# A change to a kernel

A Trainium2 kernel in Tile. Each change is traced through the code before it is run; then its result is given, and at the end why.

## The inputs

From the reference program:

~~~python
D_MODEL = 1024
BATCH = 1
SEQ = 256
DEPTH = 2
GRID_W = 64
CTX_LEN = 256
EPS = 1e-6
N_DIR = 2
D_CONV = D_MODEL // 4
D_MLSTM = D_MODEL // 2
D_LRU = D_MODEL // 4
D_MIX = D_CONV + D_MLSTM + D_LRU
CONV_WIDTH = 31
MLSTM_HEADS = 4
MLSTM_HD = D_MLSTM // MLSTM_HEADS
MLSTM_CHUNK = 128
LRU_HEADS = 4
LRU_BW = D_LRU // LRU_HEADS
LRU_CONV_WIDTH = 4
LRU_C = 8.0
SPLITS = (D_CONV, D_CONV, D_MLSTM, D_MLSTM, D_MLSTM, D_MLSTM,
          N_DIR * MLSTM_HEADS, N_DIR * MLSTM_HEADS, D_LRU, D_LRU)
IN_COLS = sum(SPLITS)
N_GROUPS = 4
EXPERTS_PER_GROUP = 4
N_EXPERTS = N_GROUPS * EXPERTS_PER_GROUP
TOP_K = 2
D_EXPERT = 512
kernel_name = 'hybrid_conv_mlstm_rglru_hmoe_dit'
~~~

The reference program's inputs, by name, type and shape:

~~~text
x: float32 [1, 256, 1024]
c: float32 [1, 1024]
ctx: float32 [1, 256, 1024]
c_ctx: float32 [1024]
w_mod: float32 [2, 1024, 6144]
b_mod: float32 [2, 6144]
norm1_g: float32 [2, 1024]
norm2_g: float32 [2, 1024]
w_in: float32 [2, 1024, 3088]
conv_w: float32 [2, 31, 256]
conv_b: float32 [2, 256]
conv_ln_g: float32 [2, 256]
conv_ln_b: float32 [2, 256]
mlstm_b_i: float32 [2, 2, 4]
mlstm_b_f: float32 [2, 2, 4]
mlstm_norm_g: float32 [2, 512]
lru_conv_w: float32 [2, 2, 4, 256]
lru_conv_b: float32 [2, 2, 256]
lru_w_a: float32 [2, 2, 4, 64, 64]
lru_b_a: float32 [2, 2, 256]
lru_w_x: float32 [2, 2, 4, 64, 64]
lru_b_x: float32 [2, 2, 256]
lru_lambda: float32 [2, 2, 256]
w_out: float32 [2, 1024, 1024]
w_rg: float32 [2, 1024, 4]
b_rg: float32 [2, 4]
w_re: float32 [2, 1024, 16]
b_re: float32 [2, 16]
w_gate: float32 [2, 16, 1024, 512]
w_up: float32 [2, 16, 1024, 512]
w_down: float32 [2, 16, 512, 1024]
final_g: float32 [1024]
~~~

## The kernel

This version passes the check below. Parts that the changes do not touch are left out, as marked.

~~~python
from contextlib import ExitStack
import concourse.bass as bass
import concourse.tile as tile
from concourse import mybir
from concourse._compat import with_exitstack
F32 = mybir.dt.float32
F32R = mybir.dt.float32r
I32 = mybir.dt.int32
AF = mybir.ActivationFunctionType
OP = mybir.AluOpType
AX = mybir.AxisListType
P = 128
D = 1024
KC = 8
NE = 16
EPS = 1e-6
BIG = 1e30
DH = 128
NTAP = 31
C_IDENT, C_MB0, C_MB1, C_TRI0, C_TRI1, C_STRICT, C_IOTA = [128 * i for i in range(7)]
C_MISC = 128 * 7
NCONST = C_MISC + 32
RING = 7
OVER = 3
NPE = 1
BP = (2, 3)
ENGS = [mybir.EngineType.PE, mybir.EngineType.Activation, mybir.EngineType.DVE]
RING2 = (2, 4)
START = {mybir.EngineType.Activation, mybir.EngineType.DVE, mybir.EngineType.Pool, mybir.EngineType.SP}
LOE = ((0, 1), (0, 1), (0, 1), (0, 1))
ORDER = [4 * g + j for j in range(4) for g in (0, 2, 1, 3)]
@with_exitstack
def hybrid_kernel(ctx, tc, x, c, cx, c_ctx, w_mod, b_mod, norm1_g, norm2_g, w_in, conv_w, conv_b, conv_ln_g,
# ... lines 34 to 37 left out
    V, S, G, T = nc.vector, nc.scalar, nc.gpsimd, nc.tensor
    keep = ctx.enter_context(tc.tile_pool(name="keep", bufs=1))
    ring = ctx.enter_context(tc.tile_pool(name="ring", bufs=RING))
    dram = ctx.enter_context(tc.tile_pool(name="dram", bufs=1, space=bass.MemoryType.DRAM))
    box = {}
    def show(name, ap):
        if dbg is not None and name in dbg:
            nc.sync.dma_start(dbg[name], ap)
    Yd = dram.tile([NE - NPE, P, D], F32, name="Yd", tag="Yd")
    cnt = [0]
    def bank(shape=(P, 512)):
        cnt[0] += 1
        return box["ps"].tile(list(shape), F32, tag="ps", name=f"ps{cnt[0]}", bufs=box["nps"])
    def kt(shape, dt=F32, name=None, tag=None, bufs=1):
        return keep.tile(list(shape), dt, name=name, tag=tag or name, bufs=bufs)
    blob = kt([P, NCONST], name="blob")
    nc.sync.dma_start(blob[:, 0:P], consts[:, 0:P])
    ident = blob[:, C_IDENT:C_IDENT + P]
# ... lines 56 to 64 left out
    def halves(a):
        return a[0].rearrange("(i p) d -> p i d", p=P)
    def hload(a, name, tag, pool=None):
        t = (pool or keep).tile([P, 2, D], F32, name=name, tag=tag, bufs=1)
        nc.sync.dma_start(t, halves(a))
        return t
    def pair(tag, name, dt=F32):
        return [kt([P, 4, 512], dt, name=f"{name}{h}", tag=f"{tag}{h}") for h in "ab"]
# ... lines 73 to 75 left out
    def rows(a, s, **kw):
        return a.rearrange(s, **kw)
# ... lines 78 to 90 left out
    rts = []
    def load_rows(gi, eng):
        rt = box["rows"][:, gi]
        o = 0
        for name, ap in groups[gi]:
            n = ap.shape[0]
            eng.dma_start(rt[o:o + n, :], ap)
            col[name] = (gi, o, n)
            o += n
        rts.append((rt, o))
    def columns(gi):
        rt, o = rts[gi]
        pc = kt([P, o], name=f"pc{gi}")
        ps = bank()
        T.transpose(ps[:, :o], rt[:o, :], ident[:o, :o])
        V.tensor_copy(pc, ps[:, :o])
        for name, _ in groups[gi]:
            _, o0, n = col[name]
            col[name] = pc[:, o0:o0 + n]
    cS = kt([P, KC, 32], name="cS")
    V.memset(cS, 0.0)
    cwh = kt([P, 2 * NTAP * 2], name="cwh")
# ... lines 113 to 115 left out
    def first_columns():
        columns(0)
        S.activation(cS[:, :, 0], col["c"], AF.Silu)
        S.activation(cS[:, :, 1], col["cc"], AF.Silu)
    def other_columns():
        for gi in (2, 3):
            columns(gi)
        V.tensor_scalar(cwh, col["cw"], 0.5, None, op0=OP.mult)
        for name, t in halfs.items():
            V.tensor_scalar(t, col[name], 0.5, None, op0=OP.mult)
        lam = col["lam"]
        lsp = kt([P, 8], name="lsp")
        lt = kt([P, 8], name="lt")
        V.tensor_scalar(lt, lam, -1.0, 0.0, op0=OP.mult, op1=OP.max)
        V.scalar_tensor_tensor(lsp, lam, -1.0, lam, op0=OP.mult, op1=OP.min)
        S.activation(lsp, lsp, AF.Exp)
        S.activation(lsp, lsp, AF.Ln, bias=onec)
        V.tensor_tensor(lsp, lsp, lt, op=OP.add)
        V.tensor_scalar(scol, lsp, -4.0, None, op0=OP.mult)
        V.tensor_scalar(snh, lsp, 2.0, None, op0=OP.mult)
    bif, brt = [], []
    def load_biases():
        for l in range(2):
            t = kt([P, 16], name=f"bif{l}")
            nc.gpsimd.dma_start(t[:, 0:8], mlstm_b_i[l].rearrange("d h -> (d h)").partition_broadcast(P))
            nc.gpsimd.dma_start(t[:, 8:16], mlstm_b_f[l].rearrange("d h -> (d h)").partition_broadcast(P))
            bif.append(t)
            t = kt([P, 20], name=f"brt{l}")
            nc.gpsimd.dma_start(t[:, 0:4], b_rg[l].partition_broadcast(P))
            nc.gpsimd.dma_start(t[:, 4:20], b_re[l].partition_broadcast(P))
            brt.append(t)
    modc = [kt([P, 48, 2], name=f"modc{l}") for l in range(2)]
    s1 = [kt([P, KC, 2], name=f"s1_{l}") for l in range(2)]
    s2 = [kt([P, KC, 2], name=f"s2_{l}") for l in range(2)]
    wn = [0]
    def wtile(src, shape, pool=None):
        wn[0] += 1
        t = (pool or ring).tile(list(shape), F32, tag="w", name=f"w{wn[0]}")
        nc.sync.dma_start(t, src)
        return t
    def split(eng, hi, lo, raw):
        S.copy(hi, raw)
        eng.tensor_tensor(lo, raw, hi.bitcast(F32), op=OP.subtract)
    def wpair(w, a):
        raw = wcols(w, a)
        wn[0] += 1
        return raw, *[ring.tile([P, KC, 256], F32R, tag="w", name=f"w{wn[0]}{p}") for p in "hl"]
    def whalf(raw, hi, lo, hf):
        sl = slice(4 * hf, 4 * hf + 4)
        split((V, G)[hf], hi[:, sl], lo[:, sl], raw[:, sl])
    def wsplit(w, a):
        r = wpair(w, a)
        for hf in range(2):
            whalf(*r, hf)
        return r[1:]
    def wcols(w, a, n=256):
        return wtile(w[:, a:a + n].rearrange("(k p) f -> p k f", p=P), [P, KC, n])
    def mod_ld(l, q):
        return [wcols(w_mod[l], q * 512 + hf * 256) for hf in range(2)]
    def mod_mm(l, q, tmp, ws=None):
        ps = bank()
        for hf in range(2):
            w = ws[hf] if ws else wcols(w_mod[l], q * 512 + hf * 256)
            for k in range(KC):
                j = k % 4
                T.matmul(ps[32 * j:32 * j + 32, hf * 256:hf * 256 + 256], cS[:, k, :], w[:, k, :],
                         start=(k < 4), stop=(k >= 4))
        mp = tmp.tile([P, 512], F32, tag="t2", name=f"mp{l}_{q}")
        S.copy(mp, ps)
        return mp
    def mod_fin(l, q, mp):
        ps2 = bank([P, 4, P])
        for f in range(4):
            T.transpose(ps2[:, f, :], mp[:, f * P:f * P + P], ident)
        mc = modc[l][:, 4 * q:4 * q + 4, :]
        V.tensor_reduce(mc, ps2.rearrange("p f (j m) -> p f m j", m=32)[:, :, 0:2, :], axis=AX.X, op=OP.add)
        b = col[f"bm{l}"][:, 4 * q:4 * q + 4]
        V.tensor_tensor(mc, mc, b.unsqueeze(2).to_broadcast([P, 4, 2]), op=OP.add)
    def mod_pair(l, q, tmp):
        mod_fin(l, q, mod_mm(l, q, tmp))
    def mod_scale(dst, l, ch, g, a=0, b=KC):
        for m in range(2):
            V.scalar_tensor_tensor(dst[l][:, a:b, m], modc[l][:, 8 * ch + a:8 * ch + b, m], 1.0,
                                   col[g][:, 8 * l + a:8 * l + b], op0=OP.add, op1=OP.mult)
    def gate_rows(l, ch, pool, tag, ms, bufs=1):
        g = {}
        for m in ms:
            t = pool.tile([P, D], F32, tag=tag, name=f"gr{l}_{ch}_{m}", bufs=bufs)
            for hf in range(2):
                ps = bank()
                for f in range(4):
                    k = 8 * ch + 4 * hf + f
                    T.transpose(ps[:, f * P:f * P + P], modc[l][:, k, m:m + 1].to_broadcast([P, P]), ident)
                S.copy(t[:, hf * 512:hf * 512 + 512], ps)
            g[m] = t
        return g
    def rstd_of(h, ss, junk, sq=None):
        if sq is None:
            for i in range(2):
                S.activation(junk[i], h[:, i, :], AF.Square, accum_out=ss[:, 0, i:i + 1])
        else:
            V.tensor_reduce(ss[:, 0, :], sq, axis=AX.X, op=OP.add)
        V.tensor_scalar(ss[:, 1, :], ss[:, 0, :], 1.0 / D, EPS, op0=OP.mult, op1=OP.add)
        G.tensor_tensor(ss[:, 2, :], ss[:, 1, :], mhalf[:, 0:2], op=OP.pow)
        return ss[:, 2]
    def norm_nat(h, xs, r):
        for i in range(2):
            V.tensor_scalar(xs[i], h[i], r[:, i:i + 1], None, op0=OP.mult)
        return xs
    def norm_t(xs, kp):
        ps = bank([P, 2, 2, P])
        for kk in range(2):
            k = 2 * kp + kk
            for i in range(2):
                T.transpose(ps[:, kk, i, :], xs[i][:, k * P:k * P + P], ident)
        return ps
    def norm_ev(ps, kp, m, l, sc, ch, dst, lo, c0, perm, tmp, tag="t2", eng=None):
        k2 = slice(2 * (kp % 2), 2 * (kp % 2) + 2)
        d = dst[kp // 2][:, k2, c0:c0 + 256]
        if lo is not None:
            cnt[0] += 1
            raw = tmp.tile([P, 2, 256], F32, tag, f"un{cnt[0]}")
        srcs = [ps[:, kk].rearrange("p i t -> p (i t)") for kk in range(2)]
        if perm:
            srcs = [a.rearrange("p (r w) -> p r w", r=4) for a in srcs]
        def put(eng, t, kk):
            k = 2 * kp + kk
            o = t[:, kk].rearrange("p (w r) -> p r w", r=4) if perm else t[:, kk]
            if eng is S:
                S.activation(o, srcs[kk], AF.Identity, bias=modc[l][:, 8 * ch + k, m:m + 1],
                             scale=sc[l][:, k, m:m + 1])
            else:
                V.tensor_scalar(o, srcs[kk], sc[l][:, k, m:m + 1], modc[l][:, 8 * ch + k, m:m + 1],
                                op0=OP.mult, op1=OP.add)
        if lo is None:
            put(S, d, 0)
            put(V, d, 1)
        else:
            for e, t in ((S, d), (V, raw)):
                for kk in range(2):
                    put(e, t, kk)
        if lo is not None:
            (eng or V).tensor_tensor(lo[kp // 2][:, k2, c0:c0 + 256], raw, d.bitcast(F32), op=OP.subtract)
    def norm_T(xs, m, l, sc, ch, dst, lo, c0, perm, tmp):
        for kp in range(4):
            norm_ev(norm_t(xs, kp), kp, m, l, sc, ch, dst, lo, c0, perm, tmp, eng=(V, G)[LOE[kp][m]])
    def thin0(ps, w, srcs, n, ks):
        for si, src in enumerate(srcs):
            for k in ks:
                j = k % 4
                T.matmul(ps[32 * j:32 * j + 32, :n], w[:, k, :], src[k // 4][:, k % 4, :n],
                         start=(si == 0 and k < 4), stop=(si == len(srcs) - 1 and k >= 4))
    def thin1(w, srcs, nt, tmp, name, ps=None):
        n = nt * P
        if ps is None:
            ps = bank()
            thin0(ps, w, srcs, n, range(KC))
        sb = tmp.tile([P, 512], F32, tag="t2", name=f"{name}s")
        S.copy(sb[:, :n], ps[:, :n])
        return sb
    def thin2(sb, nt):
        ps2 = bank([P, 4, P])
        for i in range(nt):
            T.transpose(ps2[:, i, :], sb[:, i * P:i * P + P], ident)
        return ps2.rearrange("p i (j m) -> p i m j", m=32)[:, 0:nt]
    def mixer(l, hs, fill):
        last = l == 1
        nseq = 1 if last else 2
        NO = 256 * nseq
        nto = 2 * nseq
        with tc.tile_pool(name=f"mx{l}", bufs=1, reuse_waits="tile") as mx, \
                tc.tile_pool(name=f"mp{l}", bufs=1, space=bass.MemoryType.PSUM, reuse_waits="tile") as mps:
            box["ps"], box["nps"] = mps, 8
            NB = {"t2": 4, "t4": 4, "q4": 6, "sm": 4}
            class tmp:
                @staticmethod
                def tile(shape, dt, tag, name, bufs=None):
                    return mx.tile(list(shape), dt, tag=tag, name=name, bufs=bufs or NB[tag])
            def t4(name, shape):
                return tmp.tile(shape, F32, "t4", f"{name}{l}")
            def q4(name, shape):
                return tmp.tile(shape, F32, "q4", f"{name}{l}")
            def t2(name, shape=(P, 512)):
                return tmp.tile(shape, F32, "t2", f"{name}{l}")
            def sm(name, shape, dt=F32, tag=None):
                return mx.tile(list(shape), dt, name=f"{name}{l}", tag=tag or name)
            def pump(n=1):
                for _ in range(n):
                    late = box.pop("late", None)
                    if fill:
                        box["late"] = fill.pop(0)(tmp)
                    if late:
                        late()
            ngh = sm("ngh", [P, 512])
            def ld_ngh():
                nc.sync.dma_start(ngh, mlstm_norm_g[l].partition_broadcast(P))
            def half_ngh():
                V.tensor_scalar(ngh, ngh, 0.5, None, op0=OP.mult)
            def thin_w():
                w = sm("w16", [P, KC, 32])
                V.memset(w, 0.0)
                nc.sync.dma_start(w[:, :, 0:16], w_in[l, :, 2560:2576].rearrange("(k p) e -> p k e", p=P))
                return w
            if l == 0:
                mn = tc.manual_schedule(engines=START)
                mn.__enter__()
                box["rows"] = sm("rows", [P, 4, P], tag="D")
                load_rows(0, nc.scalar)
                load_rows(1, nc.scalar)
                nc.gpsimd.dma_start(blob[:, P:], consts[:, P:])
                for gi in (2, 3):
                    load_rows(gi, nc.gpsimd)
                load_biases()
                warm = sm("warm", [P, 1])
                S.activation(warm, onec, AF.Silu)
                mw = {0: mod_ld(0, 0)}
                xin = [hload(x, "xl", "hl"), hload(cx, "xc", "B", mx)]
                mw[2] = mod_ld(0, 2)
                w16 = thin_w()
                wx = wpair(w_in[l], 2576)
                for q in (1, 3):
                    mw[q] = mod_ld(0, q)
                ld_ngh()
                first_columns()
                uh = pair("uT", f"uh{l}", F32R)
                ul = pair("uL", f"ul{l}", F32R)
                xs, pss = [], {}
                def into(m):
                    h = xin[m]
                    x2 = [t4(f"xs{m}{i}", [P, D]) for i in range(2)]
                    xs.append(norm_nat([h[:, i, :] for i in range(2)], x2, rstd_of(h, sm(f"ss{m}", [P, 3, 2]), x2)))
                def turn(kps):
                    for m in range(2):
                        for kp in kps:
                            pss[kp, m] = norm_t(xs[m], kp)
                def ev(kps):
                    for kp in kps:
                        for m in range(2):
                            norm_ev(pss[kp, m], kp, m, l, s1, 0, uh, ul, 256 * m, False, tmp, "q4", (V, G)[m])
                mp0 = mod_mm(0, 0, tmp, mw[0])
                columns(1)
                mod_fin(0, 0, mp0)
                into(0)
                into(1)
                turn((0, 1))
                whalf(*wx, 0)
                mp2 = mod_mm(0, 2, tmp, mw[2])
                whalf(*wx, 1)
                mod_fin(0, 2, mp2)
                mod_scale(s1, 0, 1, "n1", 0, 4)
                w0 = [wx[1:]]
                ev((0, 1))
            else:
                uh, ul = box["u"]
                w16 = thin_w()
                w0 = box["w0"]
                ld_ngh()
                half_ngh()
            def U(u, k):
                return u[k // 4][:, k % 4, :]
            def zT(w, c0, n, ps=None, ks=range(KC), js=range(3)):
                if ps is None:
                    ps = bank()
                hi, lo = w
                for j in js:
                    a, b = ((hi, uh), (lo, uh), (hi, ul))[j]
                    for k in ks:
                        T.matmul(ps[:, :n], a[:, k, c0:c0 + P], U(b, k)[:, :n], start=(j == 0 and k == 0),
                                 stop=(j == 2 and k == KC - 1))
                return ps
            def znat(ws, i):
                ps = bank()
                for hp, (hi, lo) in enumerate(ws):
                    j = 0
                    for a, b in ((hi, uh), (lo, uh), (hi, ul)):
                        for k in range(KC):
                            T.matmul(ps[:, 256 * hp:256 * hp + 256], U(b, k)[:, i * P:i * P + P], a[:, k, :],
                                     start=(j == 0), stop=(j == 3 * KC - 1))
                            j += 1
                return ps
            u32 = [[t.bitcast(F32) for t in u] for u in (uh, ul)]
            gps, zps = None, [None] * 2
            if l == 0:
                gps, zps = bank(), [bank() for _ in range(2)]
                def z_part(ks, js):
                    for ch in range(2):
                        zT(w0[0], ch * P, 512, zps[ch], ks, js)
                lo4, hi4 = range(4), range(4, KC)
                z_part(lo4, (0, 1))
                mp1 = mod_mm(0, 1, tmp, mw[1])
                turn((2, 3))
                mod_fin(0, 1, mp1)
                mp3 = mod_mm(0, 3, tmp, mw[3])
                thin0(gps, w16, u32, 512, lo4)
                mod_fin(0, 3, mp3)
                mod_scale(s1, 0, 1, "n1", 4, KC)
                ev((2, 3))
                z_part(lo4, (2,))
                other_columns()
                half_ngh()
                z_part(hi4, (0, 1))
                thin0(gps, w16, u32, 512, hi4)
                z_part(hi4, (2,))
                mn.__exit__(None, None, None)
            bd = sm("bd", [P, 2, 2, 2, P])
            V.memset(bd, 0.0)
            for wi, w in enumerate((lru_w_a, lru_w_x)):
                for e in range(2):
                    for d in range(2):
                        nc.sync.dma_start(bd[64 * e:64 * e + 64, wi, d, :, 64 * e:64 * e + 64],
                                          w[l, d].rearrange("(q e) i o -> e i q o", e=2)[e])
            AB = sm("AB", [P, 4, 64])
# ... lines 428 to 433 left out
            LT = sm("LT", [64, 4])
# ... lines 435 to 442 left out
            def gates1():
                gt["s"] = thin1(w16, u32, 4, tmp, f"g{l}", gps)
            def gates2():
                pg = thin2(gt["s"], 4)
                V.tensor_reduce(ig, pg[:, :, 0:16, :], axis=AX.X, op=OP.add)
                V.tensor_tensor(ig, ig, bif[l][:, None, :].to_broadcast([P, 4, 16]), op=OP.add)
                V.tensor_scalar(fm, ig[:, :, 8:16], 0.0, None, op0=OP.min)
                V.scalar_tensor_tensor(fe, ig[:, :, 8:16], -1.0, ig[:, :, 8:16], op0=OP.mult, op1=OP.min)
                S.activation(fe, fe, AF.Exp)
                S.activation(fe, fe, AF.Ln, bias=onec)
                for d in range(2):
                    V.tensor_tensor(Lf[:, :, 32 * d:32 * d + 4], fm[:, :, 4 * d:4 * d + 4],
                                    fe[:, :, 4 * d:4 * d + 4], op=OP.subtract)
            def gates3():
                pb = bank([P, 4, 4, 4])
                for d in range(2):
                    T.matmul(pb[:, d], tri[d], Lf[:, :, 32 * d:32 * d + 4], start=True, stop=True)
                    T.matmul(pb[:, 2 + d], ones, Lf[:, :, 32 * d:32 * d + 4], start=True, stop=True)
                for d in range(2):
                    V.tensor_copy(Bn[:, :, 4 * d:4 * d + 4], pb[:, d])
                    V.tensor_copy(Tb[:, :, 4 * d:4 * d + 4], pb[:, 2 + d])
                    V.tensor_tensor(AB[:, :, 32 * d:32 * d + 4], ig[:, :, 4 * d:4 * d + 4],
                                    Bn[:, :, 4 * d:4 * d + 4], op=OP.subtract)
                plt = bank([64, 4, 2])
                for i in range(4):
                    T.matmul(plt[:, i, :], Lf[:, i, :], ones[:, 0:2], start=True, stop=True)
                V.tensor_copy(LT, plt[:, :, 0])
            def gates4():
                AT = t2("AT", (64, 4, P))
# ... lines 472 to 475 left out
                MT = t2("MT", (64, 4, P))
# ... lines 477 to 488 left out
            def gates5():
                pmn = bank([P, 4, 64])
                for i in range(4):
                    T.transpose(pmn[:, i, :], gt["MT"][:, i, :], ident[:64, :64])
                for d in range(2):
                    V.tensor_copy(Mn[:, :, 4 * d:4 * d + 4], pmn[:, :, 32 * d:32 * d + 4])
                V.tensor_tensor(emt, Mn, Bn, op=OP.add)
                S.activation(emt, emt, AF.Exp, scale=-1.0)
# ... lines 497 to 544 left out
            else:
                qT = kt([P, 4, 512], name=f"qT{l}", tag="hl")
            kT = sm("kT", [P, 4, 512], tag="B")
            def z_x(wx):
                gates1()
                for ch in range(2):
                    ps = zps[ch] or zT(wx, ch * P, 512)
                    S.copy(xp[:, ch, :, 3:259], ps.rearrange("p (s t) -> p s t", s=2))
                    if last or ch == 0:
                        (gates2, gates3)[ch]()
                    lru_taps(ch)
            def z_conv(wv, wg, between):
                for ch in range(2):
                    pg = zT(wg, ch * P, NO)
                    tg = t2(f"tg{ch}")
                    S.activation(tg[:, :NO], pg[:, :NO], AF.Tanh, scale=0.5)
                    between[2 * ch]()
                    pv = zT(wv, ch * P, NO)
                    V.scalar_tensor_tensor(cb[:, ch, :, 15:271], tg[:, :NO].rearrange("p (s t) -> p s t", t=256), 1.0,
                                           pv[:, :NO].rearrange("p (s t) -> p s t", t=256), op0=OP.add, op1=OP.mult)
                    between[2 * ch + 1]()
            def z_qk(off, dst, n, scl, between):
                for hp in range(2):
                    w = wsplit(w_in[l], off + 256 * hp)
                    for hh in range(2):
                        ps = zT(w, hh * P, n)
                        S.activation(dst[:, 2 * hp + hh, :n], ps[:, :n], AF.Copy, scale=scl)
                        between[2 * hp + hh]()
                    pump()
            def none():
                pass
            chain = (gates4, lambda: lru_scan(0), gates5, lambda: lru_scan(1))
            if last:
                z_conv(w0[0], w0[1], (none,) * 4)
                z_x(wsplit(w_in[l], 2576))
                z_qk(512, qT, NO, DH ** -0.5, chain)
            else:
                z_x(w0[0])
                chain = (gates3, *chain)
                z_conv(wsplit(w_in[l], 0), wsplit(w_in[l], 256), chain[:4])
                z_qk(512, qT, NO, DH ** -0.5, (chain[4], none, none, none))
            z_qk(1024, kT, 512, 1.0, (none,) * 4)
            for ch in range(2):
                for j in range(NTAP):
                    wcol = cwh[:, (l * NTAP + j) * 2 + ch:(l * NTAP + j) * 2 + ch + 1]
                    src = cb[:, ch, :, j:j + 256]
# ... lines 591 to 593 left out
                    else:
                        V.scalar_tensor_tensor(acc[:, ch], src, wcol, acc[:, ch], op0=OP.mult, op1=OP.add)
            wr = kt([P, KC, 32], name=f"wr{l}", tag="wr")
            G.memset(wr, 0.0)
            nc.sync.dma_start(wr[:, :, 0:4], w_rg[l].rearrange("(k p) e -> p k e", p=P))
            nc.sync.dma_start(wr[:, :, 4:20], w_re[l].rearrange("(k p) e -> p k e", p=P))
            box["wr"] = wr
            STs = {}
            def st_tile(i):
                pS = bank([P, 4, P])
                for hd in range(4):
                    T.matmul(pS[:, hd, :], kT[:, hd, i * P:i * P + P], qT[:, hd, i * P:i * P + P],
                             start=True, stop=True)
                STs[i] = tmp.tile([P, 4, P], F32, "st", f"st{l}_{i}", 2)
                S.copy(STs[i], pS)
# ... lines 609 to 615 left out
            def chunk_a(n):
                X2_, kw2, qs2 = (q4(f"{s}{n}", [P, 2, 4, P]) if ok else None
                                 for s, ok in (("X", not last or n >= 2), ("kw", n < 3),
                                               ("qs", n > 0 and (not last or n >= 2))))
                for d in range(2):
                    i = orders[d][n]
                    outp = (i < 2) or not last
                    pM = bank([P, 4, P])
                    for hd in range(4):
                        T.transpose(pM[:, hd, :], Mn[:, i, 4 * d + hd:4 * d + hd + 1].to_broadcast([P, P]), ident)
                    e = P - 1 if d == 0 else 0
                    nx = tmp.tile([P, 16], F32, "nx", f"nx{l}_{n}_{d}", 6)
# ... lines 628 to 644 left out
                    if outp:
                        X = X2_[:, d]
# ... lines 647 to 658 left out
            def chunk_b(n):
                for d in range(2):
                    i, outp, nx, kw, X, qs = ch_[n, d]
                    Cd = Cs[d]
                    if outp:
                        dn = tmp.tile([P, 8], F32, "dn", f"dn{l}_{n}_{d}", 4)
# ... lines 665 to 705 left out
            def v_tile(i):
                ps = znat(wvs, i)
                S.copy(va[:, i, :, 0:P], ps.rearrange("p (h e) -> p h e", h=4))
# ... lines 709 to 728 left out
            def ln_in():
                for i in range(nto):
                    ps = bank([P, 2, P])
                    for ch in range(2):
                        T.transpose(ps[:, ch, :], acc[:, ch].rearrange("p s t -> p (s t)")[:, i * P:i * P + P], ident)
                    flat = ps.rearrange("p c e -> p (c e)")
                    V.bn_stats(bst[:, i, :], flat)
                    V.bn_aggr(bag[:, i, 0:2], bst[:, i, :])
                    V.tensor_scalar(bag[:, i, 2:3], bag[:, i, 1:2], EPS, None, op0=OP.add)
                    G.tensor_tensor(bag[:, i, 3:4], bag[:, i, 2:3], mhalf[:, 0:1], op=OP.pow)
                    V.tensor_scalar(xnat[:, i, :], flat, bag[:, i, 0:1], bag[:, i, 3:4], op0=OP.subtract, op1=OP.mult)
            def unperm(t, *src):
                if last:
                    return (t.rearrange("p (r w) -> p w r", r=4),
                            *(a.rearrange("p (w r) -> p w r", r=4) for a in src))
                return (t, *src)
# ... lines 745 to 780 left out
            def o_tile(i):
                ps = znat(wos, i)
                ogs[i] = og = t2(f"og{i}")
                S.activation(og, ps, AF.Tanh, scale=0.5)
                V.scalar_tensor_tensor(og, og, 1.0, ngh, op0=OP.add, op1=OP.mult)
            def fin_a(i):
                mst = tmp.tile([P, 4, 6], F32, "mst", f"mst{l}_{i}", 2)
                mag = tmp.tile([P, 4, 4], F32, "mag", f"mag{l}_{i}", 2)
# ... lines 789 to 798 left out
            def fin_b(i):
                ps = bank([P, 4, P])
                for hd in range(4):
                    T.transpose(ps[:, hd, :], hacc[:, i, hd * P:hd * P + P], ident)
                if last:
                    hi, lo = (m.rearrange("p h (r w) -> p h w r", r=4)[:, :, 32 * i:32 * i + 32, :]
                              for m in (mixM[0], mixM[1]))
                    src = ps.rearrange("p h (w r) -> p h w r", r=4)
                    for hd in range(4):
                        split(V, hi[:, hd], lo[:, hd], src[:, hd])
                else:
                    split(V, mixM[0][:, i], mixM[1][:, i], ps)
# ... lines 811 to 834 left out
            def MX(p, k, i):
                if 2 <= k < 6:
                    return mixM[p][:, k - 2, i * P:i * P + P] if last else mixM[p][:, i, k - 2, :]
                return (mixOh, mixOl)[p][:, k % 4, i * P:i * P + P]
# ... lines 839 to 870 left out
    def moe(l, hs, fill):
        last = l == 1
        NT = 2 if last else 4
        NTOK = NT * P
        with tc.tile_pool(name=f"mo{l}", bufs=1, reuse_waits="tile") as mo, \
                tc.tile_pool(name=f"op{l}", bufs=1, space=bass.MemoryType.PSUM, reuse_waits="tile") as ops:
            box["ps"], box["nps"] = ops, 4 if last else 6
            NB = {"t2": 3, "t4": 2, "gr": NT // 2, "sm": 4, "t8": 2, "Y": 2 if last else 3, "Yp": 2}
            yp = "Yp" if last else "t4"
            pec = range(0 if last else NE - NPE, NE)
            def mt(name, shape, dt=F32, tag=None, bufs=1):
                return mo.tile(list(shape), dt, name=f"{name}{l}", tag=tag or name, bufs=bufs)
            class tmp:
                @staticmethod
                def tile(shape, dt, tag, name, bufs=None):
                    return mo.tile(list(shape), dt, tag=tag, name=name, bufs=bufs or NB[tag])
# ... lines 887 to 890 left out
            def ewt(src, shape):
                wn[0] += 1
                ne[0] += 1
                kind = slots[ne[0] % len(slots)]
                if kind == "r":
                    t = ring.tile(list(shape), F32, tag="w", name=f"w{wn[0]}")
                elif kind == "m":
                    t = mo.tile(list(shape), F32, tag="w2", name=f"w{wn[0]}", bufs=RING2[l])
                else:
                    t = kt(shape, name=f"w{wn[0]}", tag=kind)
                nc.sync.dma_start(t, src)
                return t
            def pump(n=1):
                for _ in range(n):
                    late = box.pop("late", None)
                    if fill:
                        box["late"] = fill.pop(0)(tmp)
                    if late:
                        late()
            if not last:
                vh = mt("vh", [P, NT, D], F32R)
            def flush():
                if "late" in box:
                    box.pop("late")()
# ... lines 915 to 928 left out
            def bc(t, n=4):
                return t.unsqueeze(2).to_broadcast([P, NT, n])
            m4 = [mt(f"m4_{j}", [P, NT, 4]) for j in range(6)]
            m1 = [mt(f"m1_{j}", [P, NT]) for j in range(8)]
            def first_max(src, oh, mx_):
                V.tensor_reduce(mx_, src, axis=AX.X, op=OP.max)
                V.tensor_tensor(oh, src, bc(mx_), op=OP.is_ge)
                V.tensor_tensor(oh, oh, d4, op=OP.mult)
                V.tensor_reduce(m1[7], oh, axis=AX.X, op=OP.max)
                V.tensor_tensor(oh, oh, bc(m1[7]), op=OP.is_equal)
# ... lines 939 to 951 left out
            def spread(A, oh):
                V.tensor_tensor(A, ohg.unsqueeze(3).to_broadcast([P, NT, 4, 4]),
                                oh[:, :, None, :].to_broadcast([P, NT, 4, 4]), op=OP.mult)
            V.tensor_tensor(el, oh1, oh2, op=OP.add)
            spread(AA, el)
            AA = AA.rearrange("p i g j -> p i (g j)")
# ... lines 958 to 962 left out
            def onehot(pr):
                P2 = tmp.tile([P, NT, 256], F32R, "t4", f"P2_{l}_{pr}")
                for j in range(2):
                    e = ORDER[2 * pr + j]
                    for i in range(NT):
                        V.tensor_scalar(P2[:, i, j * P:j * P + P], iota1, pm1[:, i, e:e + 1], None, op0=OP.is_equal)
                XT = tmp.tile([P, KC, 256], F32, "t8", f"XT{l}_{pr}")
                st[pr] = XT, P2
# ... lines 971 to 1061 left out
            X2 = ops.tile([P, 512], F32, name=f"X2_{l}", tag="X2")
            Y2 = ops.tile([P, 512], F32, name=f"Y2_{l}", tag="Y2")
# ... lines 1064 to 1066 left out
            if last:
                X1 = ops.tile([P, 512], F32, name="X1", tag="X1")
                Z.append(ops.tile([P, 512], F32, name="Y3", tag="Y3"))
# ... lines 1070 to 1072 left out
            def ahead(done, less=0):
                while len(wt) < min(6 * NE, 6 * done + len(slots) - less):
                    x, j = divmod(len(wt), 6)
                    e = ORDER[x]
                    if j < 4:
                        w, hf = (w_gate, w_up)[j % 2], j // 2
                        src = w[l, e, 512 * hf:512 * hf + 512, :].rearrange("(k p) f -> p k f", p=P)
                        wt.append(ewt(src, [P, 4, 512]))
                    else:
                        hf = j - 4
                        src = w_down[l, e, 256 * hf:256 * hf + 256, :].rearrange("(k p) f -> p k f", p=P)
                        wt.append(ewt(src, [P, 2, D]))
            def load_w(x):
                g0, u0, g1, u1, d0, d1 = wt[6 * x:6 * x + 6]
                return [g0, g1, u0, u1, d0, d1]
            def gu(x, b, ps, ws):
                XT = st[x // 2][0]
                w, q = (64, 512) if b is None else (32, 256)
                c0 = (x % 2) * P + 32 * (b or 0)
                o0 = 256 * ((b or 0) % 2)
                for k in range(KC):
                    for t in range(P // w):
                        g, f0 = (t, 0) if b is None else (t // 2, 256 * (t % 2))
                        T.matmul(ps[w * t:w * t + w, o0:o0 + q], XT[:, k, c0:c0 + w],
                                 ws[2 * g + k // 4][:, k % 4, f0:f0 + q], start=(k == 0), stop=(k == KC - 1))
            def evac(x, b, ps):
                gs = tmp.tile([P, 512], F32, "t2", f"gs{l}_{x}_{b}")
                if x in pec:
                    V.tensor_tensor(gs.rearrange("p (b f) -> p b f", b=2), ps.rearrange("p (b f) -> p b f", b=2),
                                    Wc[:, x, 2 * b:2 * b + 2].unsqueeze(2).to_broadcast([P, 2, 256]), op=OP.mult)
                else:
                    S.copy(gs, ps)
                return gs
            def act(x, b, gs):
# ... lines 1107 to 1109 left out
                sg = tmp.tile([P, 4, 64], F32, "sg", f"sg{l}_{x}_{b}", 2)
                hT = tmp.tile([P, 4, 64], F32, "hT", f"hT{l}_{x}_{b}", 3)
# ... lines 1112 to 1121 left out
            def down(b, hT, ps, ws):
                w, q = (64, 512) if b == 0 else (32, 256)
                o0 = 256 if b == 2 else 0
                for k in range(4):
                    if b == 0:
                        hk = hT[:, k, :]
                    else:
                        hk = hT[:, 2 * (b - 1) + k % 2, 32 * (k // 2):32 * (k // 2) + 32]
                    for t in range(P // w):
                        T.matmul(ps[w * t:w * t + w, o0:o0 + q], hk, ws[4 + k // 2][:, k % 2, q * t:q * t + q],
                                 start=(k == 0), stop=(k == 3))
            pt_ = {}
            pend = []
            def prep(x):
# ... lines 1136 to 1147 left out
                if last:
                    PT = tmp.tile([P, 2, NT * P], F32R, "PT", f"PT{l}_{x}", 2)
                else:
                    if x == pec[0]:
                        box["PT"] = tmp.tile([P, 2, 2, NT * P], F32R, "t8", f"PT{l}")
                    PT = box["PT"][:, x - pec[0]]
# ... lines 1154 to 1157 left out
            def down_w(b, hT, ws):
                for k in range(4):
                    for h in range(2):
                        r0 = 64 * (h ^ b)
                        T.matmul(Z[h][r0:r0 + 64, :], hT[:, k, :], ws[4 + k // 2][:, k % 2, 512 * h:512 * h + 512],
                                 start=(k == 0), stop=(k == 3))
            def spread_y(x, ms):
                ys = {}
                for m in ms:
                    whole = x == NE - 1
                    if whole:
                        t2 = tmp.tile([P, 2, 512], F32, yp, f"yt{l}_{x}_{m}")
                    for h in range(2):
# ... lines 1171 to 1174 left out
                        t = tmp.tile([P, 512], F32, "Y", f"yt{l}_{x}_{m}{h}")
                        y2 = tmp.tile([P, 2, 512], F32R, yp, f"y2{l}_{x}_{m}{h}")
# ... lines 1177 to 1180 left out
            def totals():
                return [yas[i][:, 0] if yas and i < taken[0] else hs[i // 2][:, i % 2] for i in range(NT)]
            def to_tokens(x, ys, src, dst=None):
                dst = dst or src
                ts = [2 * m + ii for m in range(NT // 2) if (m, 0) in ys for ii in range(2)]
                for i in ts:
                    for h in range(2):
                        ps = bank()
                        pt = pt_[x][:, h, i * P:i * P + P]
                        for j, y in enumerate(ys[i // 2, h]):
                            T.matmul(ps, pt if len(ys[i // 2, h]) == 2 else pt.bitcast(F32), y, start=(j == 0),
                                     stop=(j == len(ys[i // 2, h]) - 1))
                        sl = slice(512 * h, 512 * h + 512)
                        V.tensor_tensor(dst[i][:, sl], src[i][:, sl], ps, op=OP.add)
            def store(x, b, ps, n_s):
                Y = tmp.tile([P, 512], F32, "Y", f"Y{l}_{x}_{b}")
                if b == 0:
                    S.copy(Y, ps)
                    nc.scalar.dma_start(Yd[x, 0:64, :].rearrange("s (h f) -> h s f", f=512), Y)
                else:
                    V.tensor_copy(Y, ps)
                    for c in range(2):
                        s0 = 64 + 32 * c
                        nc.scalar.dma_start(Yd[x, s0:s0 + 32, :].rearrange("s (h f) -> h s f", f=256),
                                            Y[:, 256 * c:256 * c + 256], cond=(n_s > s0))
            def overflow():
                n_any = nc.values_load(cnti[0:1, NE:NE + 1], min_val=0, max_val=NTOK)
                with tc.If(n_any > P):
                    cw = mt("cw", [P, NT, NE + 1])
                    cw2 = mt("cw2", [P, NT, NE])
                    fh = tmp.tile([P, 2, 512], F32, yp, f"fh{l}")
                    V.memset(cw, 0.0)
                    V.scalar_tensor_tensor(cw[:, :, 0:NE], pm1, float(P) + 0.5, Wt, op0=OP.is_gt, op1=OP.mult)
                    with tc.For_i(0, NE, 1) as ei:
                        def lw(w, k, c0):
                            wn[0] += 1
                            t = tmp.tile([P, 512], F32, "Y", f"w{wn[0]}")
                            nc.scalar.dma_start(t, w[l][bass.ds(ei, 1), k * P:k * P + P, c0:c0 + 512]
                                                .rearrange("o p f -> p (o f)"))
                            return t
                        for m in range(NT // 2):
                            for w in (w_gate, w_up):
                                pw = [bank(), bank()]
                                for k in range(KC):
                                    wk = lw(w, k, 0)
                                    vn = tmp.tile([P, 2, P], F32, "sg", f"vn{m}{k}", 2)
# ... lines 1227 to 1233 left out
                                    vk = tmp.tile([P, 2, P], F32, "hT", f"vk{m}{k}", 3)
# ... lines 1235 to 1243 left out
                            for i in range(2):
# ... lines 1245 to 1248 left out
                                ht = tmp.tile([P, 512], F32, "t2", f"ft{m}{i}")
                                V.tensor_copy(ht, pt)
                                hts.append(ht)
                            for hf in range(2):
# ... lines 1253 to 1258 left out
                                for i in range(2):
                                    hh = hs[m][:, i, sl]
                                    yt = tmp.tile([P, 512], F32, "t2", f"fy{m}{hf}{i}")
# ... lines 1262 to 1266 left out
            def fetch():
                Yf = Yd.rearrange("e s d -> (e s) d")
                for i in range(NT):
                    if i % 2 == 0:
                        ya = mt(f"ya{i}", [P, 2, 2, D], tag=("vh", "vl")[i // 2])
                    yas.append(ya[:, i % 2])
                    for cc in range(2):
                        G.indirect_dma_start(out=yas[i][:, cc, :], out_offset=None, in_=Yf,
                                             in_offset=bass.IndirectOffsetOnAxis(ap=rowi[:, cc, i:i + 1], axis=0),
                                             bounds_check=(NE - NPE) * P - 1, oob_is_err=False)
            def gate(ts):
                ps = bank()
                T.matmul(ps[:, 0:2 * NT], ident, wsel.rearrange("p c i -> p (c i)"), start=True, stop=True)
                ws2 = mt(f"ws2{ts[0]}", [P, 2, NT])
                V.tensor_copy(ws2, ps[:, 0:2 * NT].rearrange("p (c i) -> p c i", c=2))
                return ts, ws2
            def take(ts, ws2):
                taken[0] += len(ts)
                for i in ts:
                    h, y = hs[i // 2][:, i % 2, :], yas[i]
                    S.activation(y[:, 0, :], y[:, 0, :], AF.Copy, scale=ws2[:, 0, i:i + 1])
                    for hf in range(2):
                        sl = slice(512 * hf, 512 * hf + 512)
                        V.scalar_tensor_tensor(y[:, 0, sl], y[:, 1, sl], ws2[:, 1, i:i + 1], y[:, 0, sl],
                                               op0=OP.mult, op1=OP.add)
                        V.tensor_tensor(y[:, 0, sl], y[:, 0, sl], gr[i // 2][:, sl], op=OP.mult)
                        G.tensor_tensor(y[:, 0, sl], h[:, sl], y[:, 0, sl], op=OP.add)
            def count(x):
                e = ORDER[x]
                return T.value_load(cnti[0:1, e:e + 1], min_val=0, max_val=NTOK)
            n_next = count(0)
            ahead(0)
            for x in range(NE):
                e = ORDER[x]
                ws = load_w(x)
                if last and x == NE - 2:
                    fin = tmp.tile([P, 2, D], F32, "t8", "fin")
# ... lines 1304 to 1405 left out
            if last:
                ys = spread_y(NE - 1, (0,))
                xn = tmp.tile([P, 2, D], F32, "t8", "xn")
                ss = [tmp.tile([P, 4], F32, "sm", f"fs{i}") for i in range(2)]
# ... lines 1410 to 1427 left out
    def mod_late(l, q, tmp):
        mp = mod_mm(l, q, tmp)
        def fin():
            mod_fin(l, q, mp)
            if (l, q) == (1, 3):
                mod_scale(s1, 1, 1, "n1")
        return fin
# ... lines 1435 to 1440 left out
_INS = ['x', 'c', 'ctx', 'c_ctx', 'w_mod', 'b_mod', 'norm1_g', 'norm2_g', 'w_in', 'conv_w', 'conv_b', 'conv_ln_g',
# ... lines 1442 to 1444 left out
_OUTS = [((1, 256, 1024), 'float32')]
# ... lines 1446 to 1465 left out
def kernel(**inputs):
# ... lines 1467 to 1473 left out
    for name in _INS + ['consts']:
        a = _constants() if name == 'consts' else _np.ascontiguousarray(inputs[name])
        arrays[f"in_{name}_dram"] = a
        args.append(nc.dram_tensor(f"in_{name}_dram", a.shape, _mybir.dt.from_np(a.dtype), kind="ExternalInput").ap())
    for i, (shape, dtype) in enumerate(_OUTS):
        dt = _mybir.dt.from_np(_np.dtype(dtype))
        args.append(nc.dram_tensor(f"out_{i}_dram", shape, dt, kind="ExternalOutput").ap())
# ... lines 1481 to 1486 left out
~~~

## The check

Each version is built for the chip and then run in the instruction-level simulator with its race detector on. The run must end, and the outputs must be finite and agree with the reference within bounds. A version can fail by a data race, a semaphore race, a deadlock, NaN or inf, wrong values, a read of memory that it has not written, or a refusal by the build. The simulator fills memory that was never written with NaN and refuses most reads of bytes that still belong to an earlier tile. Tile gives a tile its slot at its first write; tiles of one tag take their slots in the order in which the code first writes them, while other ready work may be reordered; a deadlock over slots is found when the kernel is built.

## Change 1, to the kernel above

~~~diff
--- before.py
+++ after.py
@@ -229,7 +229,7 @@
             for i in range(2):
                 T.transpose(ps[:, kk, i, :], xs[i][:, k * P:k * P + P], ident)
         return ps
-    def norm_ev(ps, kp, m, l, sc, ch, dst, lo, c0, perm, tmp, tag="t2", eng=None):
+    def norm_ev(ps, kp, m, l, sc, ch, dst, lo, c0, perm, tmp, tag="t2", eng=None, both=None):
         k2 = slice(2 * (kp % 2), 2 * (kp % 2) + 2)
         d = dst[kp // 2][:, k2, c0:c0 + 256]
         if lo is not None:
@@ -250,21 +250,27 @@
         if lo is None:
             put(S, d, 0)
             put(V, d, 1)
-        else:
+        elif both is None:
             for e, t in ((S, d), (V, raw)):
                 for kk in range(2):
                     put(e, t, kk)
+        else:
+            both.append(([lambda kk=kk: put((S, V)[m], d, kk) for kk in range(2)],
+                         [lambda kk=kk: put((V, S)[m], raw, kk) for kk in range(2)],
+                         lambda: (eng or V).tensor_tensor(lo[kp // 2][:, k2, c0:c0 + 256], raw, d.bitcast(F32),
+                                                          op=OP.subtract)))
+            return
         if lo is not None:
             (eng or V).tensor_tensor(lo[kp // 2][:, k2, c0:c0 + 256], raw, d.bitcast(F32), op=OP.subtract)
     def norm_T(xs, m, l, sc, ch, dst, lo, c0, perm, tmp):
         for kp in range(4):
             norm_ev(norm_t(xs, kp), kp, m, l, sc, ch, dst, lo, c0, perm, tmp, eng=(V, G)[LOE[kp][m]])
-    def thin0(ps, w, srcs, n, ks):
+    def thin0(ps, w, srcs, n, ks, last=True, first=True):
         for si, src in enumerate(srcs):
             for k in ks:
                 j = k % 4
                 T.matmul(ps[32 * j:32 * j + 32, :n], w[:, k, :], src[k // 4][:, k % 4, :n],
-                         start=(si == 0 and k < 4), stop=(si == len(srcs) - 1 and k >= 4))
+                         start=(first and si == 0 and k < 4), stop=(last and si == len(srcs) - 1 and k >= 4))
     def thin1(w, srcs, nt, tmp, name, ps=None):
         n = nt * P
         if ps is None:
@@ -322,7 +328,6 @@
                 box["rows"] = sm("rows", [P, 4, P], tag="D")
                 load_rows(0, nc.scalar)
                 load_rows(1, nc.scalar)
-                nc.gpsimd.dma_start(blob[:, P:], consts[:, P:])
                 for gi in (2, 3):
                     load_rows(gi, nc.gpsimd)
                 load_biases()
@@ -335,6 +340,8 @@
                 wx = wpair(w_in[l], 2576)
                 for q in (1, 3):
                     mw[q] = mod_ld(0, q)
+                wg = wpair(w_in[l], 256)
+                nc.sync.dma_start(blob[:, P:], consts[:, P:])
                 ld_ngh()
                 first_columns()
                 uh = pair("uT", f"uh{l}", F32R)
@@ -349,22 +356,40 @@
                         for kp in kps:
                             pss[kp, m] = norm_t(xs[m], kp)
                 def ev(kps):
+                    both = []
                     for kp in kps:
                         for m in range(2):
-                            norm_ev(pss[kp, m], kp, m, l, s1, 0, uh, ul, 256 * m, False, tmp, "q4", (V, G)[m])
+                            norm_ev(pss[kp, m], kp, m, l, s1, 0, uh, ul, 256 * m, False, tmp, "q4", (V, G)[m], both)
+                    for hi, _, _ in both:
+                        for f in hi:
+                            f()
+                    for _, un, _ in both:
+                        for f in un:
+                            f()
+                    for _, _, lo in both:
+                        lo()
+                def warm_up(n):
+                    for _ in range(n):
+                        T.matmul(wps[:, 0:P], ident, ident, start=True, stop=True)
                 mp0 = mod_mm(0, 0, tmp, mw[0])
                 columns(1)
                 mod_fin(0, 0, mp0)
+                wps = bank()
+                warm_up(7)
                 into(0)
                 into(1)
                 turn((0, 1))
-                whalf(*wx, 0)
                 mp2 = mod_mm(0, 2, tmp, mw[2])
+                warm_up(3)
+                w0 = [wx[1:]]
+                sl = slice(0, 4)
+                V.tensor_copy(wx[1][:, sl], wx[0][:, sl])
+                G.tensor_tensor(wx[2][:, sl], wx[0][:, sl], wx[1][:, sl].bitcast(F32), op=OP.subtract)
+                mod_fin(0, 2, mp2)
+                warm_up(6)
+                mod_scale(s1, 0, 1, "n1", 0, 4)
+                ev((0, 1))
                 whalf(*wx, 1)
-                mod_fin(0, 2, mp2)
-                mod_scale(s1, 0, 1, "n1", 0, 4)
-                w0 = [wx[1:]]
-                ev((0, 1))
             else:
                 uh, ul = box["u"]
                 w16 = thin_w()
@@ -396,7 +421,8 @@
             u32 = [[t.bitcast(F32) for t in u] for u in (uh, ul)]
             gps, zps = None, [None] * 2
             if l == 0:
-                gps, zps = bank(), [bank() for _ in range(2)]
+                zps = [bank() for _ in range(2)]
+                gps = wps
                 def z_part(ks, js):
                     for ch in range(2):
                         zT(w0[0], ch * P, 512, zps[ch], ks, js)
@@ -405,17 +431,22 @@
                 mp1 = mod_mm(0, 1, tmp, mw[1])
                 turn((2, 3))
                 mod_fin(0, 1, mp1)
+                other_columns()
+                thin0(gps, w16, u32[:1], 512, lo4, False)
                 mp3 = mod_mm(0, 3, tmp, mw[3])
-                thin0(gps, w16, u32, 512, lo4)
+                warm_up(0)
                 mod_fin(0, 3, mp3)
+                z_part(lo4, (2,))
+                thin0(gps, w16, u32[1:], 512, lo4, False, False)
                 mod_scale(s1, 0, 1, "n1", 4, KC)
                 ev((2, 3))
-                z_part(lo4, (2,))
-                other_columns()
+                z_part(hi4, (0, 1))
+                thin0(gps, w16, u32[:1], 512, hi4, False, False)
+                for hf in range(2):
+                    whalf(*wg, hf)
                 half_ngh()
-                z_part(hi4, (0, 1))
-                thin0(gps, w16, u32, 512, hi4)
                 z_part(hi4, (2,))
+                thin0(gps, w16, u32[1:], 512, hi4, True, False)
                 mn.__exit__(None, None, None)
             bd = sm("bd", [P, 2, 2, 2, P])
             V.memset(bd, 0.0)
@@ -581,7 +612,7 @@
             else:
                 z_x(w0[0])
                 chain = (gates3, *chain)
-                z_conv(wsplit(w_in[l], 0), wsplit(w_in[l], 256), chain[:4])
+                z_conv(wsplit(w_in[l], 0), wg[1:], chain[:4])
                 z_qk(512, qT, NO, DH ** -0.5, (chain[4], none, none, none))
             z_qk(1024, kT, 512, 1.0, (none,) * 4)
             for ch in range(2):
~~~

### Trace

1. Hunks in order.
- `norm_ev` gains `both`: it collects closures for `d`, `raw` and `lo`, then returns.
- `thin0` gains `last`/`first`, which alter the start/stop flags.
- The `blob[:, P:]` load moves from the Pool queue to the SP queue, after the weight loads.
- `wg = wpair(w_in[l], 256)` adds three tiles of tag "w" (RING 7).
- `ev` runs all hi, then all raw, then all lo; `warm_up` writes `wps[:, 0:P]`.
- The first half of `wx` is split on DVE and Pool; `whalf(*wx, 1)` moves behind `ev`.
- `gps = wps`; `thin0` is cut into four calls; `other_columns` moves up; `z_conv` takes `wg[1:]`.

2. Closures. Could the lambdas bind a late `m`, `d` or `raw`? Each `norm_ev` call has its own frame, and `kk=kk` fixes the inner index. For m=0, `d` is written by ScalarE and `raw` by VectorE; for m=1 the engines swap. Each `lo` follows both in list order. `raw` is complete for kk=0 and 1, and `d.bitcast(F32)` covers the same [P,2,256]. Every byte read has a writer.

3. Operands. VectorE now writes `d` (F32R in SBUF) from one PSUM input with two [P,1] F32 scalars, and `V.tensor_copy(wx[1][:, sl], wx[0][:, sl])` rounds F32 to F32R. Both are one-input operations with F32R outputs, as `onehot` also has. Pool reads only SBUF in `wx` and in `lo`. Since lo = raw - hi, hi + lo restores raw whichever engine rounds. ScalarE and VectorE read one `pss` bank; the Trainium skill's PSUM page makes a collision of such reads an error, but Tile orders two engines on one bank of a tile. Closed.

4. `thin0` flags. Calls: u hi with k 0..3 (first), u lo with k 0..3, u hi with k 4..7, u lo with k 4..7 (last). The first call starts each quadrant j=0..3 once; calls two to four have `first=False`, so they add. Stop is true only for `last=True, si == 0, k >= 4`, once for each quadrant. Total per quadrant: 2 sources × 2 k, as before.

5. Does warm-up data leak into `gps`? `warm_up` writes columns 0..127 of `wps` with start and stop. The Trainium skill's PSUM page says a first matmul clears the bits over the bank in the quadrants it writes, then overwrites. The four starts of `thin0` write all 512 columns in all four quadrants. The sum begins clean.

6. Banks (8 slots), by first write: columns(0) 1, mp0 2, columns(1) 3, mod_fin 4, wps 5, turn 6..9, mp2 10, mod_fin 11, zps 12 and 13, mp1 14, turn 15..18, mod_fin 19, columns 20 and 21, mp3 22, mod_fin 23. The peak is at the second `turn`: wps, two zps, mp1, four pss = 8. Number 19 needs mp1's bank, freed by `S.copy(mp, ps)`, which follows the first `ev` and `whalf(*wx, 1)` on ScalarE. 20 follows 19's reduce on VectorE, 21 follows 20's copy, 22 follows 21's copy, 23 follows mp3's copy. All these are met.

7. Ring slots, by first write: q0a, q0b, q2a, q2b, wx raw, q1a, q1b fill seven. q3a and q3b take the q0 slots after `mod_mm(0, 0)`. The new wg raw takes q2a's, wx h takes q2b's. wx l then has no free slot: wx raw is held by its own split. It needs q1a, freed by `mod_mm(0, 1)`. That call stands in the code behind `z_part(lo4, (0, 1))`, whose j=1 matmuls read wx l. Is this a cycle?

8. `START` lists Activation, DVE, Pool and SP, not PE, so PE work that is ready may pass waiting work, if no line left out orders PE. The bank order still demands that zps 12 and 13 be first written before mp1's bank 14. Their first writes are j=0, `(hi, uh)`, for ch 0 and ch 1; they read wx h and uh, not wx l.

9. Can uh be written while Pool waits at wx l? uh comes from the hi list on ScalarE and VectorE. VectorE before it: the wx h copy, the `mod_fin(0, 2)` reduce and add, `mod_scale`; ScalarE: the mp2 copy. None needs Pool's stalled result. So j=0 of both chunks runs, then mp1's 16 matmuls, with q1 already loaded and one bank left (wps + four pss + two zps = 7). q1a frees and wx l is written. The circle opens, on the strength of PE being outside the fixed order of `START`.

10. SP queue. wg raw waits for `mod_mm(0, 2)`, whose bank 10 follows the turn banks, hence xs. The `x` and `cx` loads stand earlier on SP, so xs does not wait behind wg. The blob load stands behind wg. Only if `mhalf` lay in blob would `rstd_of` close a circle, and only if `onec` lay there would `warm` read it too early. Their definitions are in lines left out; no claim is made.

11. Printed readers of `blob[:, P:]`, such as `tri` in `gates3` and `iota1` in `onehot`, come after the moved load. `ident` is the separate first load, before any warm-up.

12. wg's later slots: wg h takes q1b's; wg l takes the next one freed, from q3 or from wx raw after `whalf(*wx, 1)`. `mod_mm(0, 3)` precedes these in code and depends on neither. In `z_conv` the other `wsplit` needs three slots: wg raw is already free, wg h/l and at most wx h/l are held, so three remain. `z_conv`'s parameter `wg` hides the outer name harmlessly, and w_in columns 256..511 are the same source as before.

13. `q4` has 6 slots: the first `ev` takes four raws, the second four more. The seventh raw waits for a lo of the first `ev`, which stands earlier on VectorE or Pool. `other_columns` transposes only rows groups 2 and 3, loaded earlier.

14. Weighing: no printed line gives a wrong value, an unwritten read or a race. The riskiest access is the first write of wx l, waiting on `mod_mm(0, 1)`; the line that closes it is `START` without PE, together with `zT`'s j=0 using only hi. A deadlock there, or through the unseen `mhalf`, is the remaining risk. The forecast is a pass.

Verdict before the run: it passes the check (chance of passing: 70 in 100).

### Result

The version deadlocked.

~~~text
DeadlockException: Deadlock detected!
Tile wr1_8665 (needed by I-8666, InstMemset from kernel.py::628) is waiting for a slot of tag 'wr' of pool 'keep' (bufs=1); all of that tag's slots are held by wr0_1207.
Tile cb0_526 (needed by I-527, InstMemset from kernel.py::567) is waiting for a slot of tag 't4' of pool 'mx0' (bufs=4); all of that tag's slots are held by xs000_207, xs010_208, xs100_216, xs110_217.
Tile w6l_144 (needed by I-268, InstTensorTensor from kernel.py::387) is waiting for a slot of tag 'w' of pool 'ring' (bufs=7); all of that tag's slots are held by w10_151, w11_153, w5_141, w6h_143, w7_145, w8_147, w9_149.
Tile hl_2514 (needed by I-2515, InstDMACopy from kernel.py::69) is waiting for a slot of tag 'uLa' of pool 'keep' (bufs=1); all of that tag's slots are held by ul0a_167.
If the tiles on a line above must be live at the same time, raise bufs= for their tag or give some of them another tag.
  line 1512, in kernel: with _tile.TileContext(nc) as tc:
~~~

## Trying a fix

Step 7 found this circle; steps 8 and 9 wrongly opened it. I-268, line 387, is Pool's `wx[2]` subtract; its tile `w6l` lacks a slot because `w11`, the added raw `wg`, took one that `mod_mm(0, 2)` freed. One cure is to have `w6l` written before `w11`. The `wr`, `t4`, `uLa` lines are likely followers.

~~~diff
--- before.py
+++ after.py
@@ -341,5 +341,4 @@
                 for q in (1, 3):
                     mw[q] = mod_ld(0, q)
-                wg = wpair(w_in[l], 256)
                 nc.sync.dma_start(blob[:, P:], consts[:, P:])
                 ld_ngh()
@@ -386,4 +385,5 @@
                 V.tensor_copy(wx[1][:, sl], wx[0][:, sl])
                 G.tensor_tensor(wx[2][:, sl], wx[0][:, sl], wx[1][:, sl].bitcast(F32), op=OP.subtract)
+                wg = wpair(w_in[l], 256)
                 mod_fin(0, 2, mp2)
                 warm_up(6)
~~~

The two slots of q2 now go to wx h and wx l, both freed by `mod_mm(0, 2)` ahead of `z_part`. The raw `wg` waits for a q1 slot, and nothing before `mod_mm(0, 1)` reads it. At its split five of seven slots are held: wx h/l and the three wg tiles. The constants and `ngh` stay ahead of it on SP. An unseen `onec` inside `blob` remains the main risk; a pass is likelier. Chance of passing: 77 in 100.

The patched version passed the check.

By the count, `w6l` is again the eleventh first write of tag "w" and needs no release by `mod_mm(0, 1)`; the pass bears this out, and the left-out definition of `onec` did no harm; the patched version was not run on a chip. The patch cures the slot circle and keeps the early `wg` load, but gives up its earliest start: the raw tile now waits for a later release. The try named a q1 slot, but it may as well be the slot of wx raw, which `whalf(*wx, 1)` frees and which stands in the code before `mod_mm(0, 1)`. Nor do the constants and `ngh` "stay" ahead of the raw `wg` on SP: in change 1 they stood behind it, and the patch puts them ahead. The run tested the other hunks only together.

## Why change 1 failed

The message shows a tile that waits while all slots of its tag are held; the check's rule adds that first writes within a tag keep code order. Before the change, w6l's first write was the eleventh of tag "w", and 7 slots plus the four releases by `mod_mm(0, 0)` and `mod_mm(0, 2)` covered it. The added load made it the twelfth. The release of wx raw by `whalf(*wx, 1)` could not help, since it comes after the write of w6l itself. The next release that does not wait for that write stood in the code behind `z_part(lo4, (0, 1))`, which reads w6l.

On a chip. The build stops while the instructions are being ordered, so no program exists and nothing reaches a chip.

The trace in hindsight. Step 7 counted the slots rightly and found the circle. Steps 8 and 9 opened it wrongly: "PE work that is ready may pass waiting work" was drawn from `START` alone and read as a guarantee that `mod_mm(0, 1)` would overtake the blocked j=1 matmuls; in the lines left out, `tc.manual_schedule(engines={mybir.EngineType.PE})` around the whole kernel keeps PE in the written order. `START` lacking PE does not promise that overtaking; the message does not show which PE instruction stood still.

Step 14 repeats the error by naming `START` as the closing line. Step 10's possible second deadlock, through `mhalf` behind the moved blob load, is not borne out: ul0a appears as a holder, so the normalised data had been produced. In the patched version the blob load stands ahead of the raw `wg` load. Step 12's slot plan for `wg` h and l was not reached in the failing build; in the patched version the raw tile takes a later slot, and the build passes.

To carry over. When a prefetch adds a tile to a shared tag, count the tiles first written up to each later one against the slots plus the releases that stand in the code before that tile's first reader, leaving out any release that itself waits for the tile's write, as wx raw's does here. If the next release stands behind a reader of the waiting tile, do not count on reordering to open the circle; move the prefetch's first write behind the waiting tile's, or, as the message offers, raise `bufs` or give the prefetch another tag.
